# A change to a kernel

A Trainium2 kernel in raw Bass. Each change is traced through the code before it is run; then its result is given, and at the end why.

## The inputs

From the reference program:

~~~python
D_MODEL = 1024
BATCH = 1
SEQ = 512
DEPTH = 1
HEAD_DIM = 64
N_HEADS_A = 8
N_KV_A = 2
GROUP_A = N_HEADS_A // N_KV_A
N_HEADS_B = 8
WINDOW = 128
WIN_BLOCK = 128
T5_BUCKETS = 32
T5_MAX_DIST = 128
GRID_W = 64
NA_ROWS = 8
NA_COLS = 16
PEER_HEADS = 8
PEER_KEYS = 128
N_EXPERTS = PEER_KEYS * PEER_KEYS
PEER_QDIM = 256
PEER_HALF = PEER_QDIM // 2
PEER_TOPK = 16
PEER_CHUNK = 128
EPS = 1e-6
NEG = -1e30
W_QA = N_HEADS_A * HEAD_DIM
W_KVA = N_KV_A * HEAD_DIM
W_B = N_HEADS_B * HEAD_DIM
D_MIX = W_QA + W_B
D_IN = W_QA + 2 * W_KVA + 3 * W_B
IN_SPLITS = [W_QA, W_QA + W_KVA, W_QA + 2 * W_KVA, W_QA + 2 * W_KVA + W_B, W_QA + 2 * W_KVA + 2 * W_B]
A_Q_HEADS = 8
A_KV_HEADS = 2
A_GROUP = A_Q_HEADS // A_KV_HEADS
B_HEADS = 4
B_V_DIM = 2 * HEAD_DIM
A_Q = A_Q_HEADS * HEAD_DIM
A_KV = A_KV_HEADS * HEAD_DIM
B_QK = B_HEADS * 2 * HEAD_DIM
B_V = B_HEADS * B_V_DIM
MIX_WIDTH = A_Q + B_V
IN_WIDTH = A_Q + 2 * A_KV + 2 * B_QK + B_V
D_FF = 4 * D_MODEL
ROPE_THETA = 10000.0
def setup_inputs(seed=0):
    out = dict(first_inputs(seed))
    for name, value in second_inputs(seed + 1).items():
        if name != "x":
            out[name + "_2"] = value
    return out
def setup_inputs(seed=0):
    import zlib
    import numpy as np
    out = dict(_drawn_inputs(seed))
    spreads = {}
    factors = {'norm1_g': 4.501,
     'sink_a': 8.0,
     'out_norm_a': 4.168,
     'out_norm_b': 4.125,
     'a_q_norm_g_2': 8.0,
     'a_k_norm_g_2': 8.0,
     'b_q_norm_g_2': 5.29,
     'b_k_norm_g_2': 7.051,
     'lambda_q1_2': 5.926,
     'lambda_k1_2': 4.593,
     'lambda_q2_2': 4.564,
     'lambda_k2_2': 8.0}
    for name, (base, spread) in spreads.items():
        noise = np.random.default_rng([zlib.crc32(name.encode()), seed]).standard_normal(out[name].shape)
        drawn = base * np.exp(spread * noise) if base else spread * noise
        out[name] = __import__('jax').numpy.asarray(drawn.astype(out[name].dtype))
    for name, factor in factors.items():
        out[name] = (out[name] * factor).astype(out[name].dtype)
    return out
~~~

## The kernel

This version passes the check below. Parts that the changes do not touch are left out, as marked.

~~~python
from contextlib import ExitStack
import numpy as np
import concourse.bass as bass
from concourse import mybir
F32 = mybir.dt.float32
U32 = mybir.dt.uint32
BF16 = mybir.dt.bfloat16
F32R = mybir.dt.float32r
ALU = mybir.AluOpType
ACT = mybir.ActivationFunctionType
AX = mybir.AxisListType
D = 1024
S = 512
NT = 4
KB = 256
EPS = 1e-6
NEG = -1e30
LOW = -3.0e38
RING = 6
D_FF = 4096
LAMBDA_INIT = 0.8 - 0.6 * 1.0
class Lane:
    def __init__(self, sem, eng, serial=False):
        self.sem = sem
        self.eng = eng
        self.serial = serial
        self.count = 0
        self.waited = {}
    def wait(self, *tokens):
        for token in tokens:
            if token is None:
                continue
            if isinstance(token, list):
                self.wait(*token)
                continue
            sem, value = token
            if self.waited.get(sem.name, 0) < value:
                self.waited[sem.name] = value
                if self.eng is not None:
                    self.eng.wait_ge(sem, value)
    def do(self, fn, *waits, apart=False):
        self.wait(*waits)
        if self.serial and self.count and not apart:
            self.wait((self.sem, self.count))
        self.count += 1
        if self.eng is not None:
            fn(self.eng).then_inc(self.sem, 1)
        return (self.sem, self.count)
    def quiet(self, fn, *waits):
        self.wait(*waits)
        if self.eng is not None:
            fn(self.eng)
class Landing:
    def __init__(self, sem):
        self.sem = sem
        self.count = 0
    def load(self, lane, out, in_, *waits):
        lane.wait(*waits)
        self.count += 16
        if lane.eng is not None:
            lane.eng.dma_start(out, in_).then_inc(self.sem, 16)
        return (self.sem, self.count)
    def gather(self, lane, out, table, idx, *waits):
        lane.wait(*waits)
        self.count += 16
        if lane.eng is not None:
            lane.eng.indirect_dma_start(out, None, table, bass.IndirectOffsetOnAxis(ap=idx, axis=0)).then_inc(self.sem, 16)
        return (self.sem, self.count)
class Bank:
    def __init__(self, t):
        self.t = t
        self.drained = []
        self.held = False
N_DMA_SEMS = 64
ADA_PE = (1, 3, 5, 10, 11, 12, 13, 14, 15)
ADA_LATE = ADA_PE[3:]
PARTS = [(kb, 16) for kb in (36, 52, 92, 180)] + [(kb, 8) for kb in (60, 68, 76, 84, 92, 100, 108, 116, 124, 164, 172, 180, 188)]
def block_program(nc, a, out):
    with ExitStack() as ctx:
        sems = {n: ctx.enter_context(nc.semaphore(n)) for n in ("pe", "act", "dve", "pool")}
        dma_sems = [ctx.enter_context(nc.semaphore(f"dma{n}")) for n in range(N_DMA_SEMS)]
        parts = {}
        for kb, size in PARTS:
            with nc.sbuf_tensor(f"before{kb}_{size}", [128, kb * KB], F32):
                with nc.sbuf_tensor(f"part{kb}_{size}", [128, size * KB], F32R) as t:
                    parts[kb, size] = t[:, :]
        arena_t = ctx.enter_context(nc.sbuf_tensor("arena", [128, 196 * KB], F32))
        smalls_t = ctx.enter_context(nc.sbuf_tensor("smalls", [128, 8 * KB + 128], F32))
        uint_t = ctx.enter_context(nc.sbuf_tensor("uint", [128, 768], U32))
        psum = [ctx.enter_context(nc.psum_tensor(f"bank{n}", [128, 512], F32)) for n in range(8)]
        mem = (sems, dma_sems, arena_t[:, :], parts, smalls_t[:, :], uint_t[:, :], psum)
        block = ctx.enter_context(nc.Block())
        @block.sync
        def _(e):
            plan(a, out, mem, "sp", e)
        @block.scalar
        def _(e):
            plan(a, out, mem, "act", e)
        @block.vector
        def _(e):
            plan(a, out, mem, "dve", e)
        @block.gpsimd
        def _(e):
            plan(a, out, mem, "pool", e)
        @block.tensor
        def _(e):
            plan(a, out, mem, "pe", e)
def plan(a, out, mem, live, eng):
    sems, dma_sems, arena, parts, smalls, uint, psum = mem
    pe = Lane(sems["pe"], eng if live == "pe" else None)
    act = Lane(sems["act"], eng if live == "act" else None, serial=True)
    dve = Lane(sems["dve"], eng if live == "dve" else None, serial=True)
    pool = Lane(sems["pool"], eng if live == "pool" else None, serial=True)
    sp = Lane(None, eng if live == "sp" else None)
    names = [0]
    def landing():
        names[0] += 1
        return Landing(dma_sems[names[0] - 1])
    def at(kb, words):
        lo = int(kb * KB)
        return arena[:, lo:lo + words]
    banks = [Bank(t) for t in psum]
    turn = [0]
    def bank(among=(2, 3, 4, 5, 6, 7)):
        while True:
            turn[0] += 1
            b = banks[among[turn[0] % len(among)]]
            if not b.held:
                return b
    def hold():
        b = bank()
        b.held = True
        return b
    def release(b, t):
        b.held = False
        b.drained = [t]
    x = at(0, 4096).rearrange("p (i d) -> p i d", i=NT)
    slot = [at(16 + 4 * n, 1024) for n in range(5)]
    w_raw = [at(36 + 8 * n, 2048) for n in range(3)]
    ada_w = [at(108 + 8 * n, 2048).rearrange("p (k n) -> p k n", k=8) for n in range(8)]
    qz = at(124, 16 * 512).rearrange("p (m z t) -> p m z t", m=8, z=2)
    kT = at(156, 5 * 512).rearrange("p (m t) -> p m t", m=5)
    v1 = at(166, 4 * 640).rearrange("p (i n) -> p i n", i=NT)
    hT = [parts[kb, 16].rearrange("p (k t) -> p k t", k=8) for kb in (92, 180)]
    w_out = at(36, 8192).rearrange("p (k n) -> p k n", k=8)
    bias_a = at(68, 8 * 384).rearrange("p (h j) -> p h j", h=8)
    bias_b = [at(80 + 2 * n, 512) for n in range(4)]
    keysT = [at(84, 1024), at(104, 1024)]
    o = at(180, 4096).rearrange("p (i d) -> p i d", i=NT)
    prob = [at(108 + 2 * n, 512) for n in range(4)]
    probT = [at(116 + 2 * n, 512).rearrange("p (k q) -> p k q", k=4) for n in range(3)]
    junk = at(88, 1024)
    tmp = at(92, 1024)
    mixT = [at(96 + 4 * n, 1024).rearrange("p (k q) -> p k q", k=8) for n in range(2)]
    h2 = o
    w_q = at(108, 16 * 1024).rearrange("p (k n) -> p k n", k=8)
    score = at(68, 2048)
    cand = at(76, 2048)
    qry = [at(76 + 2 * n, 512) for n in range(2)]
    qryT = [at(80 + 2 * n, 512).rearrange("p (m t) -> p m t", m=4) for n in range(2)]
    ring = [at(kb, 2048) for kb in (36, 44, 52, 60, 88, 96)]
    used = [0]
    def small(words):
        lo = used[0]
        used[0] += words
        assert used[0] <= 8 * KB + 128
        return smalls[:, lo:lo + words]
    ident = small(128)
    eps = small(1)
    one = small(128)
    brow = [at(176 + n, 256) if n < 4 else at(24 + n, 256) for n in range(8)]
    c_col = small(8)
    c_tmp = small(8)
    late = small(1024)
    cb = late.rearrange("p (k n) -> p k n", k=8)
    half_q, half_1 = small(2), small(2)
    sink = small(8)
    gain_o = small(8)
    stats = small(64)
    mx = small(64).rearrange("p (i h) -> p i h", i=NT)
    nm = small(64).rearrange("p (i h) -> p i h", i=NT)
    rs = small(64).rearrange("p (i h) -> p i h", i=NT)
    iota = small(16)
    gate_w = [small(128) for _ in range(2)]
    z = small(128)
    zg = small(128)
    diag = [at(16 + 0.5 * n, 128) for n in range(3)]
    top_i = uint[:, 0:256]
    top_c = uint[:, 256:384]
    tmp_u = uint[:, 384:512]
    idx = [uint[:, 512:640], uint[:, 640:768]]
    l_const = landing()
    l_x = [landing() for _ in range(NT)]
    l_c = landing()
    t_c = l_c.load(sp, c_col, a["c"])
    t_x = [l_x[i].load(sp, x[:, i, :], a["x"][128 * i:128 * i + 128, :]) for i in range(NT)]
    l_g1 = landing()
    t_g1 = l_g1.load(sp, slot[0], a["norm1_g"].partition_broadcast(128))
    l_const.load(act, ident, a["ident"])
    l_const.load(act, iota, a["iota"].partition_broadcast(128))
    l_const.load(act, sink, a["sink"].partition_broadcast(128))
    t_const = l_const.load(act, gain_o, a["gain_o"])
    t_half = []
    for column, value in ((half_q, 0.125), (half_1, 1.0)):
        for n in (0, 1):
            t_half.append(dve.do(lambda e: e.memset(column[64 * n:64 * n + 64, n:n + 1], value)))
            t_half.append(dve.do(lambda e: e.memset(column[64 * n:64 * n + 64, 1 - n:2 - n], 0.0)))
    t_ones = [dve.do(lambda e: e.memset(one, 1.0)), dve.do(lambda e: e.memset(eps, EPS))]
    t = act.do(lambda e: e.activation(c_tmp, c_col, ACT.Exp, scale=-1.0), t_c)
    t = dve.do(lambda e: e.tensor_scalar(c_tmp, c_tmp, 1.0, None, ALU.add), t, t_c)
    t = dve.do(lambda e: e.reciprocal(c_tmp, c_tmp), t)
    t_cs = dve.do(lambda e: e.tensor_tensor(c_tmp, c_tmp, c_col, ALU.mult), t)
    t_cb = dve.do(lambda e: e.tensor_copy(cb, c_tmp.unsqueeze(2).to_broadcast([128, 8, 128])), t_cs)
    l_ada = [landing() for _ in range(8)]
    l_brow = [landing() for _ in range(8)]
    l_win = [landing() for _ in range(3)]
    ada_read = [None] * 8
    landed = {}
    def ada_place(n):
        return n % 8 if n < 16 else n % 2
    def load_ada(n):
        s = ada_place(n)
        cols = slice(256 * n, 256 * n + 256)
        tw = l_ada[s].load(sp, ada_w[s], a["w_ada"][:, cols].rearrange("(k p) n -> p k n", p=128), ada_read[s])
        tb = l_brow[s].load(sp, brow[s][0:1, :], a["b_ada"][:, cols], ada_read[s])
        landed[n] = [tw, tb]
    ada_sum = [at(32 + n, 256) for n in range(2)]
    sum_read = [None, None]
    summed = {}
    def ada_columns(n):
        s, v = ada_place(n), ada_sum[n % 2]
        t = dve.do(lambda e: e.tensor_scalar(v, ada_w[s][:, 0, :], c_tmp[:, 0:1], None, ALU.mult), landed[n], t_cs, sum_read[n % 2])
        for k in range(1, 8):
            t = dve.do(lambda e: e.scalar_tensor_tensor(v, ada_w[s][:, k, :], c_tmp[:, k:k + 1], v, ALU.mult, ALU.add), t)
        ada_read[s] = summed[n] = dve.do(lambda e: e.tensor_tensor(v[0:1, :], v[0:1, :], brow[s][0:1, :], ALU.add), t)
    def ada_total(n):
        b, s = bank(), ada_place(n)
        if n in ADA_PE:
            for k in range(8):
                pe.quiet(lambda e: e.matmul(b.t[:, 0:256], cb[:, k, :], ada_w[s][:, k, :], start=(k == 0), stop=False),
                         t_cb, landed[n], b.drained)
            ada_read[s] = pe.do(lambda e: e.matmul(b.t[:, 0:256], one[0:1, :], brow[s][0:1, :], start=False, stop=True), t_ones)
            return b, ada_read[s]
        sum_read[n % 2] = pe.do(lambda e: e.matmul(b.t[:, 0:256], one, ada_sum[n % 2], start=True, stop=True),
                                summed[n], t_ones, b.drained)
        return b, sum_read[n % 2]
    def shift_chunk(n, dst, free):
        b, t = ada_total(n)
        b.drained = [act.do(lambda e: e.activation(dst, b.t[:, 0:256], ACT.Copy), t, free)]
        return b.drained[0]
    def scale_chunk(n, gain, free):
        b, t = ada_total(n)
        b.drained = [dve.do(lambda e: e.scalar_tensor_tensor(gain, b.t[:, 0:256], 1.0, gain, ALU.add, ALU.mult), t, free)]
        return b.drained[0]
    H = [slice(0, 512), slice(512, 1024)]
    Q = [slice(256 * n, 256 * n + 256) for n in range(4)]
    for n in range(8):
        load_ada(n)
    win_v = a["w_in"].rearrange("(k p) n -> p k n", p=128)
    raw_read = [None] * 3
    win_land = {}
    def load_win(c):
        if c < 9:
            win_land[c] = l_win[c % 3].load(sp, w_raw[c % 3].rearrange("p (k n) -> p k n", k=8),
                                            win_v[:, :, 256 * c:256 * c + 256], raw_read[c % 3])
    for c in range(3):
        load_win(c)
    t_ada = []
    for n in range(9):
        if n < 8 and n not in ADA_PE:
            ada_columns(n)
        if n > 0:
            t_ada.append(shift_chunk(n - 1, slot[1][:, Q[n - 1]], None) if n < 5 else scale_chunk(n - 1, slot[0][:, Q[n - 5]], t_g1))
            load_ada(n + 7)
    def inverse_rms(ss, width, *waits):
        t = act.do(lambda e: e.activation(ss, ss, ACT.Sqrt, bias=eps, scale=1.0 / width), t_ones, *waits)
        return dve.do(lambda e: e.reciprocal(ss, ss), t)
    def inverse_rms_steps(ss, width, *waits):
        t = act.do(lambda e: e.activation(ss, ss, ACT.Sqrt, bias=eps, scale=1.0 / width), t_ones, *waits)
        yield
        return dve.do(lambda e: e.reciprocal(ss, ss), t)
    def sum_squares(src, scratch, dst, *waits):
        return act.do(lambda e: e.activation(scratch, src, ACT.Square, accum_out=dst), *waits)
    ss1 = stats[:, 0:4]
    for i in range(NT):
        t = sum_squares(x[:, i, :], slot[2], ss1[:, i:i + 1], t_x[i])
    t_r1 = inverse_rms(ss1, D, t)
    def transpose_blocks(src, n, copy_to, waits, lanes):
        done = []
        for f in range(0, n, 4):
            b = bank()
            m = min(4, n - f)
            for q in range(m):
                fn = lambda e, q=q: e.transpose(b.t[:, 128 * q:128 * q + 128], src[:, 128 * (f + q):128 * (f + q) + 128], ident)
                if q < m - 1:
                    pe.quiet(fn, waits, t_const, b.drained)
                else:
                    t = pe.do(fn, waits, t_const, b.drained)
            view = b.t[:, 0:128 * m].rearrange("p (k q) -> p k q", k=m)
            b.drained = [copy_to(f, m, view, t, lanes[(f // 4) % len(lanes)])]
            done += b.drained
        return done
    def copy(lane, dst, src, *waits):
        if lane is act:
            return act.do(lambda e: e.activation(dst, src, ACT.Copy), *waits)
        return dve.do(lambda e: e.tensor_copy(dst, src), *waits)
    def split(hi, lo, src, *waits, lane=dve):
        t = act.do(lambda e: e.activation(hi, src, ACT.Copy), *waits)
        return lane.do(lambda e: e.tensor_tensor(lo, src, hi.bitcast(F32), ALU.subtract), t, *waits)
    def product(out_ap, lhs, rhs, first, last_, waits, tell=False):
        pe.quiet(lambda e: e.matmul(out_ap, lhs[0], rhs[0], start=first, stop=False), waits)
        pe.quiet(lambda e: e.matmul(out_ap, lhs[0], rhs[1], start=False, stop=False))
        fn = lambda e: e.matmul(out_ap, lhs[1], rhs[0], start=False, stop=last_)
        if last_ or tell:
            return pe.do(fn)
        pe.quiet(fn)
    w_hi = [parts[60 + 8 * n, 8] for n in range(2)]
    w_lo = [parts[76 + 8 * n, 8] for n in range(2)]
    t_win, win_read = {}, [None] * 2
    def split_win(c):
        if c < 9:
            t_win[c] = raw_read[c % 3] = split(w_hi[c % 2], w_lo[c % 2], w_raw[c % 3], win_land[c], win_read[c % 2], lane=pool)
    split_win(0)
    hn = [slot[2], at(172, 1024)]
    t_hn_read = [None, None]
    t_hT, t_hn = [], {}
    for i in range(NT + 1):
        if i < NT:
            dst = hn[i % 2]
            t = dve.do(lambda e: e.scalar_tensor_tensor(dst, x[:, i, :], ss1[:, i:i + 1], slot[0], ALU.mult, ALU.mult),
                       t_r1, t_ada, t_x[i], t_hn_read[i % 2])
            t_norm1 = t_hn[i] = dve.do(lambda e: e.tensor_tensor(dst, dst, slot[1], ALU.add), t)
        if i > 0:
            cols = slice(128 * i - 128, 128 * i)
            t_hT += transpose_blocks(hn[(i - 1) % 2], 8, lambda f, m, view, t, lane: split(
                hT[0][:, f:f + m, cols], hT[1][:, f:f + m, cols], view, t), [t_hn[i - 1]], [act])
            t_hn_read[(i - 1) % 2] = (pe.sem, pe.count)
    l_g2 = landing()
    t_g2 = l_g2.load(sp, slot[0], a["norm2_g"].partition_broadcast(128), t_norm1)
    t_mod = [[], [], [], []]
    split_win(1)
    rest = [n for n in range(8, 24) if n not in ADA_LATE]
    def begin_ada():
        if rest:
            ada_columns(rest[0])
    def end_ada(n=None):
        if n is None:
            if not rest:
                return
            n = rest.pop(0)
        which = (n - 8) // 4
        dst, free = ((slot[2], t_hn_read), (slot[1], t_norm1), (slot[0], t_g2), (slot[3], t_ada))[which]
        fn = scale_chunk if which == 2 else shift_chunk
        t_mod[which].append(fn(n, dst[:, Q[n % 4]], free))
        following = n + 8 if n < 10 else n + 2 if n >= 16 else 24
        if following < 24:
            load_ada(following)
    t_q, t_k = [None] * 8, [None] * 5
    full = {}
    def drain(m):
        b, t = full.pop(m)
        if m < 4 or 5 <= m < 9:
            n = m if m < 4 else m - 1
            act.do(lambda e: e.activation(qz[:, n, 0, :], b.t[:, :], ACT.Copy, scale=half_q[:, 0:1]), t, t_half, ada_read[2:8])
            t_q[n] = act.do(lambda e: e.activation(qz[:, n, 1, :], b.t[:, :], ACT.Copy, scale=half_q[:, 1:2]))
            release(b, t_q[n])
        else:
            n = 0 if m == 4 else m - 8
            t_k[n] = copy(dve, kT[:, n, :], b.t[:, :], t, t_hn_read, ada_read[2:8])
            release(b, t_k[n])
    for c in range(9):
        if c > 0:
            split_win(c + 1)
        wv = [w[c % 2].rearrange("p (k n) -> p k n", k=8) for w in (w_hi, w_lo)]
        for m in (2 * c, 2 * c + 1):
            begin_ada()
            if m < 13:
                b = hold()
                for k in range(8):
                    t = product(b.t[:, :], [w[:, k, 128 * (m % 2):128 * (m % 2) + 128] for w in wv], [h[:, k, :] for h in hT],
                                k == 0, k == 7, [t_win[c], t_hT, b.drained])
                full[m] = b, t
                if m == 1:
                    for n in ADA_LATE:
                        end_ada(n)
                    drain(0)
                if m > 0:
                    drain(m)
            else:
                lo, wd, tiles = (128, 128, range(NT)) if m == 13 else (0, 256, (0, 1) if m % 2 == 0 else (2, 3))
                dst = 0 if m == 13 else 128 + 256 * (c - 7)
                for i in tiles:
                    b = bank()
                    for k in range(8):
                        t = product(b.t[:, 0:wd], [h[:, k, 128 * i:128 * i + 128] for h in hT], [w[:, k, lo:lo + wd] for w in wv],
                                    k == 0, k == 7, [t_win[c], t_hT, b.drained])
                    t_v = copy(act, v1[:, i, dst:dst + wd], b.t[:, 0:wd], t, t_hn_read, ada_read[2:8])
                    b.drained = [t_v]
            end_ada()
            if m % 2 == 0:
                load_win(c + 3)
        win_read[c % 2] = (pe.sem, pe.count)
    t_proj = (pe.sem, pe.count)
    assert not rest
    t_ada_read = ada_read + sum_read
    t_gate1, t_shift2, t_scale2, t_gate2 = t_mod
    l_wout, l_ba, l_keys = landing(), landing(), landing()
    t_ba = l_ba.load(sp, bias_a, a["bias_a"].rearrange("h p j -> p h j"), t_proj)
    t_wout = l_wout.load(act, w_out, a["w_out"].rearrange("(k p) n -> p k n", p=128), t_proj)
    l_bb = [landing() for _ in range(4)]
    bb_read = [None] * 4
    n_prob, n_probT = 4, 3
    prob_read = [t_ada_read] * n_prob
    probT_read = [t_ada_read] * n_probT
    acc_o = {}
    t_o = {}
    units = [(i, g, h) for i in range(NT) for g in (0, 1) for h in range(8)]
    def att_scores(u):
        i, g, h = units[u]
        lo, hi = (max(0, i - 1), min(NT - 1, i + 1)) if g == 0 else (0, NT - 1)
        nk = hi - lo + 1
# ... lines 422 to 425 left out
        else:
            m, km, par = 4 + h // 2, 1 + h // 2, h % 2
            s = h % 4
            landed_b = l_bb[s].load(sp, bias_b[s], a["bias_b"][h, 128 * i:128 * i + 128, :], bb_read[s], t_proj)
            bias = bias_b[s]
        b = bank()
        t = pe.do(lambda e: e.matmul(b.t[:, 0:128 * nk], qz[:, m, par, 128 * i:128 * i + 128],
                                     kT[:, km, 128 * lo:128 * hi + 128], start=True, stop=True),
                  t_q[m], t_k[km], b.drained)
        P = prob[u % n_prob][:, 0:128 * nk]
        c = 8 * g + h
        first = sink[:, h:h + 1] if g == 0 else LOW
        t = dve.do(lambda e: e.tensor_tensor_reduce(out=P, in0=b.t[:, 0:128 * nk], in1=bias, scale=1.0, scalar=first,
                                                    op0=ALU.add, op1=ALU.max, accum_out=mx[:, i, c:c + 1]),
                   t, landed_b, t_const, prob_read[u % n_prob])
        b.drained = [t]
# ... lines 442 to 445 left out
    def att_transpose(u, t):
        i, g, h = units[u]
        nk = (min(NT - 1, i + 1) - max(0, i - 1) + 1) if g == 0 else NT
        PT = probT[u % n_probT]
        tt = transpose_blocks(prob[u % n_prob], nk, lambda f, m, view, t, lane: copy(
            lane, PT[:, 0:m, :], view, t, probT_read[u % n_probT]), [t], [act if u % 2 else dve])
        prob_read[u % n_prob] = (pe.sem, pe.count)
        return tt
    def att_values(u, t):
# ... lines 455 to 461 left out
        PT = probT[u % n_probT]
        for q in range(nk):
            fn = lambda e, q=q: e.matmul(b.t[:, 64 * h:64 * h + 64], PT[:, q, :], v1[:, lo + q, c0:c0 + 64],
                                         start=(q == 0), stop=(q == nk - 1))
            w = [t, t_v, b.drained]
            tt = pe.do(fn, w) if q == nk - 1 else pe.quiet(fn, w)
        probT_read[u % n_probT] = tt
        if h == 7:
            cs = slice(8 * g, 8 * g + 8)
            if g == 0:
                te = dve.do(lambda e: e.tensor_tensor(nm[:, i, cs], sink, nm[:, i, cs], ALU.add), prob_done[u])
                te = act.do(lambda e: e.activation(nm[:, i, cs], nm[:, i, cs], ACT.Exp), te)
                te = dve.do(lambda e: e.tensor_tensor(rs[:, i, cs], rs[:, i, cs], nm[:, i, cs], ALU.add), te)
            else:
                te = prob_done[u]
# ... lines 477 to 488 left out
    def sums(i):
        for g in (0, 1):
            t = sum_squares(o[:, i, 512 * g:512 * g + 512], junk[:, 0:512], ss_o[:, i, g:g + 1], t_o[i, g], t_proj)
        return t
    def mix(i, t_ro):
        for g in (0, 1):
            part = o[:, i, 512 * g:512 * g + 512]
            t = act.do(lambda e: e.activation(part, part, ACT.Copy, scale=ss_o[:, i, g:g + 1]), t_ro)
        mT = mixT[i % 2]
        def scaled(f, m, view, t, lane):
            gain = gain_o[:, f:f + m].unsqueeze(2).to_broadcast([128, m, 128])
            return dve.do(lambda e: e.tensor_tensor(mT[:, f:f + m, :], view, gain, ALU.mult), t, mixT_read[i % 2], t_const)
        mixed[i] = transpose_blocks(o[:, i, :], 8, scaled, [t], [dve]), (pe.sem, pe.count)
    def project_out(i):
        tm, t_o_read = mixed[i]
        mT = mixT[i % 2]
        for half in (0, 1):
            b = hold()
            for k in range(8):
                fn = lambda e: e.matmul(b.t[:, :], mT[:, k, :], w_out[:, k, H[half]], start=(k == 0), stop=(k == 7))
                w = [tm, t_wout, b.drained]
                t = pe.do(fn, w) if k == 7 else pe.quiet(fn, w)
                if k % 2:
                    yield
            t = dve.do(lambda e: e.tensor_tensor(tmp[:, H[half]], b.t[:, :], slot[2][:, H[half]], ALU.mult), t, t_gate1, t_proj)
            release(b, t)
            t = dve.do(lambda e: e.tensor_tensor(x[:, i, H[half]], x[:, i, H[half]], tmp[:, H[half]], ALU.add), t)
        mixT_read[i % 2] = (pe.sem, pe.count)
        t_x1.append(t)
        t = sum_squares(x[:, i, :], junk, ss2[:, i:i + 1], t)
        yield
        t = yield from inverse_rms_steps(ss2[:, i:i + 1], D, t)
        t = dve.do(lambda e: e.scalar_tensor_tensor(h2[:, i, :], x[:, i, :], ss2[:, i:i + 1], slot[0], ALU.mult, ALU.mult),
                   t, t_scale2, t_o_read)
        yield
        t_h2[i] = dve.do(lambda e: e.tensor_tensor(h2[:, i, :], h2[:, i, :], slot[1], ALU.add), t, t_shift2)
        yield
    def outputs(tiles, t_ro):
        for i in tiles:
            if i not in mixed:
                mix(i, t_ro)
                yield
            if i + 1 in tiles:
                mix(i + 1, t_ro)
                yield
            yield from project_out(i)
    def inverse_rms_end(steps):
        try:
            next(steps)
        except StopIteration as end:
            return end.value
# ... lines 540 to 559 left out
    wq_v = a["w_query"].rearrange("(k p) n -> p k n", p=128)
    t_wq = [l_wq[n].load(sp, w_q[:, :, 512 * n:512 * n + 512], wq_v[:, :, 512 * n:512 * n + 512], t_att) for n in range(4)]
    t_keys = [l_keys.load(sp, keysT[n], a["keysT"][:, 1024 * n:1024 * n + 1024], t_att, bb_read) for n in (0, 1)][-1]
    for _ in first_out:
        pass
# ... lines 565 to 577 left out
    def top16(heads, t):
        t = [t] * len(heads)
        def each(fn):
            for n, head in enumerate(heads):
                t[n] = dve.do(lambda e: fn(e, *head), t[n], apart=n > 0)
        each(lambda e, src, v, ix: e.max(v[:, 0:8], src))
        yield
# ... lines 585 to 592 left out
    def choose(i, gathered):
# ... lines 594 to 598 left out
        def best(n, t):
            for h in (2 * n, 2 * n + 1):
                for t_b in top16([(score[:, 256 * h + 128 * half:256 * h + 128 * half + 128], top_v[:, h, half, :],
                                   ti_v[:, h, half, :]) for half in (0, 1)], t):
                    yield
                t = t_b
            t_best.append(t)
        behind = iter(())
        for n in range(4):
            b = hold()
            for k in range(8):
                fn = lambda e: e.matmul(b.t[:, :], h2T[:, k, :], w_q[:, k, 512 * n:512 * n + 512], start=(k == 0), stop=(k == 7))
                w = [tt, t_wq[n], b.drained]
                t = pe.do(fn, w) if k == 7 else pe.quiet(fn, w)
                next(behind, None)
                yield
# ... lines 615 to 624 left out
            for r in range(4):
                m = 4 * n + r
                fn = lambda e: e.matmul(b.t[:, 128 * r:128 * r + 128], qT[:, r, :],
                                        keysT[m // 8][:, 128 * (m % 8):128 * (m % 8) + 128], start=True, stop=True)
                w = [tqT, t_keys, b.drained]
                t = pe.do(fn, w) if r == 3 else pe.quiet(fn, w)
            qT_read[n % 2] = t
            t = copy(act, score[:, 512 * n:512 * n + 512], b.t[:, :], t, last["score"], t_att)
# ... lines 633 to 647 left out
        for lo in (0, 4):
            hs, cs = slice(lo, lo + 4), slice(16 * lo, 16 * lo + 64)
            t = dve.do(lambda e: e.tensor_tensor(c4[:, hs], in0[:, hs], in1[:, hs], ALU.add), t, qT_read)
            tf = dve.do(lambda e: e.tensor_copy(top_f[:, hs].rearrange("p h b k -> p (h b k)"), top_i[:, 32 * lo:32 * lo + 128]), t)
            yield
# ... lines 653 to 656 left out
            for half in (0, 1):
# ... lines 658 to 665 left out
                yield
                t = dve.do(lambda e: e.tensor_reduce(e_f[half][:, cs], hot[:, cs], AX.X, ALU.add), t)
                yield
            t = dve.do(lambda e: e.scalar_tensor_tensor(ci_f[:, cs], e_f[0][:, cs], 128.0, e_f[1][:, cs], ALU.mult, ALU.add), t)
            t_idx = dve.do(lambda e: e.tensor_copy(idx[i % 2][:, cs], ci_f[:, cs]), t, gathered)
            g = gw[:, hs]
# ... lines 672 to 674 left out
            t = act.do(lambda e: e.activation(g, g, ACT.Exp), t)
            t = dve.do(lambda e: e.tensor_reduce(red[:, hs], g, AX.X, ALU.add), t)
            t = dve.do(lambda e: e.reciprocal(red[:, hs], red[:, hs]), t)
            t = dve.do(lambda e: e.tensor_tensor(g, g, red[:, hs].unsqueeze(2).to_broadcast([128, 4, 16]), ALU.mult), t)
            ready[i].append((t_idx, t))
            yield
        last["score"] = t
# ... lines 682 to 689 left out
    def gather_tile(i, background):
# ... lines 691 to 693 left out
        def finish(j):
# ... lines 695 to 701 left out
            for half in (0, 1):
                fn = lambda e, half=half: e.matmul(acc[half].t[:, :], d, ring[r][:, 1024 + 512 * half:1536 + 512 * half],
                                                   start=(j == 0), stop=(j == 127))
                w = [td, t_landed, acc[half].drained]
                t = pe.do(fn, w) if half else pe.quiet(fn, w)
            diag_read[n % 3] = t
            ring_read[r] = [t, tz]
            last["gate"][i % 2] = td
            return t
        for j in range(128):
# ... lines 712 to 714 left out
            tz = dve.do(lambda e, r=r, j=j: e.tensor_tensor_reduce(
                out=zjunk, in0=ring[r][:, 0:1024], in1=h2[:, i, :], scale=1.0, scalar=0.0,
                op0=ALU.mult, op1=ALU.add, accum_out=z[:, j:j + 1]), tl, last.get("z"))
            landed_z[j] = (tl, tz)
            if j >= 1:
# ... lines 720 to 729 left out
    def after_gather(i, t_acc, z_last):
        t2 = slot[1]
        for half in (0, 1):
            t = dve.do(lambda e, half=half: e.tensor_tensor(t2[:, H[half]], acc[half].t[:, :], slot[3][:, H[half]], ALU.mult), t_acc, t_gate2, last.get("t2"))
            acc[half].drained = [t]
        t = dve.do(lambda e: e.tensor_tensor(x[:, i, :], x[:, i, :], t2, ALU.add), t)
        yield
        ssf = stats[:, 16 + i:17 + i]
        ssa = stats[:, 20 + i:21 + i]
        t = sum_squares(x[:, i, :], t2, ssf, t)
        t = inverse_rms(ssf, D, t)
        t = dve.do(lambda e: e.scalar_tensor_tensor(x[:, i, :], x[:, i, :], ssf, slot[2], ALU.mult, ALU.mult), t, t_fg)
        yield
        t = sum_squares(x[:, i, :], t2, ssa, t)
        t = inverse_rms(ssa, D, t)
        t = last["gains"] = dve.do(lambda e: e.scalar_tensor_tensor(t2, x[:, i, :], ssa, slot[4], ALU.mult, ALU.mult), t, t_ag)
        yield
        t_hT2[i] = transpose_blocks(t2, 8, lambda f, m, view, t, lane: copy(
# ... lines 748 to 750 left out
    def chain(*gens):
        for g in gens:
            yield from g
# ... lines 754 to 756 left out
    def project2(i):
        parts = []
        for lo, hi in ((0, 512), (512, 1024), (1024, 1536), (1536, 1792), (1792, 2304)):
            b = hold()
            for k in range(8):
                fn = lambda e: e.matmul(b.t[:, 0:hi - lo], hT2[i][:, k, :], w_in2[k][:, lo:hi], start=(k == 0), stop=(k == 7))
                w = [t_hT2[i], t_win2, b.drained]
                t = pe.do(fn, w) if k == 7 else pe.quiet(fn, w)
                yield
            for dst, c0, c1 in ((rqk[i], lo, min(hi, 1664)), (v2[i], max(lo, 1664), hi)):
                if c0 < c1:
                    d0 = c0 if dst is rqk[i] else c0 - 1664
                    t_part = copy(act, dst[:, d0:d0 + c1 - c0], b.t[:, c0 - lo:c1 - lo], t, t_chosen, t_raw_free)
            release(b, t_part)
            parts.append(t_part)
        t_v2.append(t_part)
        t_raw[i] = parts
        yield
# ... lines 775 to 784 left out
    ring_read = [[t_out1, t_h2, (dve.sem, dve.count)]] * RING
    t_fg = l_fg.load(act, slot[2], a["final_g"].partition_broadcast(128), t_x1)
    t_ag = l_ag.load(act, slot[4], a["attn_norm_g"].partition_broadcast(128), t_ada_read)
    t_acc = None
    for i in range(NT):
        work = []
        if i > 0:
            work.append(after_gather(i - 1, t_acc, last["z"]))
        if i == 0:
            work += [rest_of_0, choose(1, None)]
        elif i < 3:
            work.append(choose(i + 1, last["idx_read"]))
        else:
            work += [project2(0), project2(1), project2(2)]
        t_acc = gather_tile(i, chain(*work))
        if i == 2:
            t_chosen = [t for pair in ready[3] for t in pair] + [last["h2T"]]
            w2_v = a["w_in_2"].rearrange("(k p) n -> p k n", p=128)
            t_win2 = [l_win2.load(sp, w_in2[k], w2_v[:, k, :], t_chosen) for k in range(8)][-1]
    qz2 = at(36, 16 * 512).rearrange("p (m z t) -> p m z t", m=8, z=2)
    kT2 = at(88, 5 * 512).rearrange("p (m t) -> p m t", m=5)
    sq = slot[4]
    gain = at(24, 1664)
    rope = at(100.5, 512).rearrange("p (i c d) -> p i c d", i=NT, c=2)
# ... lines 809 to 813 left out
    t_projected = (pe.sem, pe.count)
    l_b2.load(sp, lam_v, a["lam"].partition_broadcast(128), t_chosen)
    l_b2.load(sp, subln, a["subln"].partition_broadcast(128), t_chosen)
    l_b2.load(sp, rope, a["rope"].rearrange("i p c d -> p i c d"), t_ring)
    for _ in after_gather(3, t_acc, last["z"]):
        pass
    t_gathered = [t_acc, last["z"], last["t2"], t_chosen]
    t_b2 = l_b2.load(sp, gain, a["gain_qk"].partition_broadcast(128), last["gains"])
    lam = stats[:, 24:26]
    rr = small(26)
    t_qk2 = []
    t_rope = {}
    def head_norms(i):
        qk = rqk[i]
        qk3 = qk.rearrange("p (h d) -> p h d", d=64)
        for lo, hi in ((0, 16), (16, 26)):
            part = sq[:, 0:64 * (hi - lo)]
            t = act.do(lambda e: e.activation(part, qk[:, 64 * lo:64 * hi], ACT.Square), t_raw[i], last["gains"], (dve.sem, dve.count))
            yield
            t = dve.do(lambda e: e.tensor_reduce(rr[:, lo:hi], part.rearrange("p (h d) -> p h d", d=64), AX.X, ALU.add), t)
            yield
        t = inverse_rms(rr, 64, t)
# ... lines 836 to 847 left out
        for part in range(4):
            d0, d1 = 16 * part, 16 * (part ^ 1)
            sin = rope[:, i, 1, d0:d0 + 16].unsqueeze(1).to_broadcast([128, 10, 16])
            t2 = dve.do(lambda e: e.tensor_tensor(rb[:, :, d0:d0 + 16], qa[:, :, d1:d1 + 16], sin, ALU.mult), t)
        t_rope[i] = dve.do(lambda e: e.tensor_tensor(qk[:, 512:1152], rot[0], rot[1], ALU.add), t1, t2)
        yield
    def place_heads(i):
        def place(f, m, view, t, lane):
            cols = slice(128 * i, 128 * i + 128)
            if f < 8:
                t1 = act.do(lambda e: e.activation(qz2[:, f:f + m, 0, cols], view, ACT.Copy, scale=half_1[:, 0:1]), t, t_half, t_ring)
                t2 = dve.do(lambda e: e.tensor_scalar(qz2[:, f:f + m, 1, cols], view, half_1[:, 1:2], None, ALU.mult), t1, t_half, t_ring)
                return [t1, t2]
            return copy(lane, kT2[:, f - 8:f - 8 + m, cols], view, t, t_ring)
        t_qk2.extend(transpose_blocks(rqk[i], 13, place, [t_rope[i]], [act, dve]))
    t_raw_free = t_gathered
# ... lines 864 to 872 left out
    for n in (0, 1):
        t = dve.do(lambda e, n=n: e.tensor_tensor_reduce(
            out=sq[:, 0:64], in0=lam_v[:, 128 * n:128 * n + 64], in1=lam_v[:, 128 * n + 64:128 * n + 128], scale=1.0, scalar=0.0,
            op0=ALU.mult, op1=ALU.add, accum_out=lam[:, n:n + 1]), t_b2)
    t = act.do(lambda e: e.activation(lam, lam, ACT.Exp), t)
    t = dve.do(lambda e: e.tensor_tensor(lam[:, 0:1], lam[:, 1:2], lam[:, 0:1], ALU.subtract), t)
    t_lam = dve.do(lambda e: e.tensor_scalar(lam[:, 0:1], lam[:, 0:1], -LAMBDA_INIT, None, ALU.add), t)
    neg_lam = lam[:, 0:1]
    for i in range(NT):
# ... lines 882 to 885 left out
    l_wo2, l_bias2 = landing(), landing()
    t_bias2 = l_bias2.load(sp, bias2, a["bias_2"].rearrange("h p j -> p h j"), t_proj2)
    t_wo2 = l_wo2.load(sp, w_out2, a["w_out_2"].rearrange("(k p) n -> p k n", p=128), t_proj2)
    t_mg = l_mg.load(sp, slot[2], a["mlp_norm_g"].partition_broadcast(128), t_rot)
    o2 = at(180, 4096).rearrange("p (i d) -> p i d", i=NT)
    prob = [at(kb, 512) for kb in (154, 156, 158, 160, 176, 178)]
# ... lines 892 to 899 left out
    def scores2(u):
        i, g, h = units2[u]
        out_p = []
        for c in ((0,) if g == 0 else (0, 1)):
            s = p_turn[0] % 6
            p_turn[0] += 1
            P = prob[s]
# ... lines 907 to 909 left out
            else:
                m, km, par, col = h, 1 + h, c, 8 + 2 * h + c
            t = pe.do(lambda e: e.matmul(b.t[:, :], qz2[:, m, par, 128 * i:128 * i + 128], kT2[:, km, :], start=True, stop=True),
                      t_qk2, b.drained)
            m_c, n_c, r_c = mx[:, i, col:col + 1], nm[:, i, col:col + 1], rs[:, i, col:col + 1]
# ... lines 915 to 938 left out
    def transpose2(u, st):
        s, t = st
        PT = probT[u % 3]
        tt = transpose_blocks(prob[s], 4, lambda f, m, view, t, lane: copy(
            lane, PT, view, t, probT_read[u % 3]), [t], [act if u % 2 else dve])
        prob_read[s] = (pe.sem, pe.count)
        return tt
    def values2(u, t, t_exp):
# ... lines 947 to 950 left out
        PT = probT[u % 3]
# ... lines 952 to 972 left out
    hn = [slot[1], slot[3], slot[4], slot[0]]
# ... lines 974 to 1035 left out
    def load_mlp(c):
        if c >= len(plan_mlp):
            return
        kind, half, n = plan_mlp[c]
        if kind == "up":
            dst, src = mlp_raw[c % 3].rearrange("p (k n) -> p k n", k=8), up_v[:, :, 256 * n:256 * n + 256]
        else:
            dst, src = mlp_raw[c % 3].rearrange("p (f n) -> p f n", f=4), down_v[:, 4 * n:4 * n + 4, H[half]]
        mlp_land[c] = l_mlp[c % 3].load(sp, dst, src, mlp_read[c % 3])
# ... lines 1045 to 1051 left out
    def turn3(i):
        cols = slice(128 * i, 128 * i + 128)
        t_hT3.extend(transpose_blocks(hn[i], 8, lambda f, m, view, t, lane: split(
            hT3[0][:, f:f + m, cols], hT3[1][:, f:f + m, cols], view, t, t_att2), [h3[i]], [act]))
    def split_chunk(c):
        t_split[c] = split(w_hi[c % 2], w_lo[c % 2], mlp_raw[c % 3], mlp_land[c], part_read[c % 2], t_rot)
        mlp_read[c % 3] = t_split[c]
        load_mlp(c + 3)
# ... lines 1060 to 1073 left out
    for g in (0, 1):
# ... lines 1075 to 1092 left out
        for half in (0, 1):
# ... lines 1094 to 1106 left out
            for i in range(NT):
# ... lines 1108 to 1110 left out
                if g == 1:
                    t_end = l_out.load(sp, out[128 * i:128 * i + 128, H[half]], x[:, i, H[half]], t)
    sp.wait(t_end)
def _bucket(rel):
    import math
    n = np.abs(rel)
    big = 8 + (np.log(np.maximum(n, 1).astype(np.float32) / np.float32(8)) / np.float32(math.log(16)) * np.float32(8)).astype(np.int32)
    return np.where(rel > 0, 16, 0) + np.where(n < 8, n, np.minimum(big, 15))
def _rope():
    half = 32
    t = np.arange(S)
    freq = (1.0 / (10000.0 ** (np.arange(0, half, 2, dtype=np.float32) / np.float32(half)))).astype(np.float32)
    ar = (t // 64).astype(np.float32)[:, None] * freq[None, :]
    ac = (t % 64).astype(np.float32)[:, None] * freq[None, :]
    cos = np.concatenate([np.cos(ar), np.cos(ar), np.cos(ac), np.cos(ac)], axis=1)
    sin = np.concatenate([-np.sin(ar), np.sin(ar), -np.sin(ac), np.sin(ac)], axis=1)
    return np.stack([cos, sin], axis=1).astype(np.float32).reshape(4, 128, 2, 64)
_PAIR = [64 * h + d for b in range(4) for h in (b, b + 4) for d in range(64)]
def _layout(i):
# ... lines 1130 to 1160 left out
    r["gain_qk"] = np.concatenate([np.tile(f[n][0], m) for n, m in (
# ... lines 1162 to 1168 left out
def kernel(**inputs):
    import concourse.bacc as _bacc
    from concourse.bass_utils import run_bass_kernel_spmd as _run
    nc = _bacc.Bacc("TRN2", target_bir_lowering=False, num_devices=1)
    arrays = _layout(inputs)
    aps = {n: nc.dram_tensor(f"in_{n}", v.shape, F32, kind="ExternalInput").ap() for n, v in arrays.items()}
    out = nc.dram_tensor("out_y", (S, D), F32, kind="ExternalOutput").ap()
    block_program(nc, aps, out)
    r = _run(nc, [{f"in_{n}": v for n, v in arrays.items()}], core_ids=[0])
    return r.results[0]["out_y"].reshape(1, S, D)
~~~

## The check

Each version is built for the chip and then run in the instruction-level simulator with its race detector on. The run must end, and the outputs must be finite and agree with the reference within bounds. A version can fail by a data race, a semaphore race, a deadlock, NaN or inf, wrong values, a read of memory that it has not written, or a refusal by the build. The simulator fills memory that was never written with NaN and refuses most reads of bytes that still belong to an earlier tile.

## Change 1, to the kernel above

~~~diff
--- before.py
+++ after.py
@@ -72,8 +72,7 @@
         self.drained = []
         self.held = False
 N_DMA_SEMS = 64
-ADA_PE = (1, 3, 5, 10, 11, 12, 13, 14, 15)
-ADA_LATE = ADA_PE[3:]
+ADA_PE = (1, 3, 5, 7, 8, 9, 10, 11)
 PARTS = [(kb, 16) for kb in (36, 52, 92, 180)] + [(kb, 8) for kb in (60, 68, 76, 84, 92, 100, 108, 116, 124, 164, 172, 180, 188)]
 def block_program(nc, a, out):
     with ExitStack() as ctx:
@@ -168,7 +167,7 @@
     ident = small(128)
     eps = small(1)
     one = small(128)
-    brow = [at(176 + n, 256) if n < 4 else at(24 + n, 256) for n in range(8)]
+    brow = [at(28 + n % 4, 256)[32 * (n // 4):32 * (n // 4) + 1, :] for n in range(8)]
     c_col = small(8)
     c_tmp = small(8)
     late = small(1024)
@@ -217,29 +216,31 @@
     ada_read = [None] * 8
     landed = {}
     def ada_place(n):
-        return n % 8 if n < 16 else n % 2
+        return n % 8 if n < 12 else n % 2
     def load_ada(n):
         s = ada_place(n)
         cols = slice(256 * n, 256 * n + 256)
         tw = l_ada[s].load(sp, ada_w[s], a["w_ada"][:, cols].rearrange("(k p) n -> p k n", p=128), ada_read[s])
-        tb = l_brow[s].load(sp, brow[s][0:1, :], a["b_ada"][:, cols], ada_read[s])
+        tb = l_brow[s].load(sp, brow[s], a["b_ada"][:, cols], ada_read[s])
         landed[n] = [tw, tb]
     ada_sum = [at(32 + n, 256) for n in range(2)]
     sum_read = [None, None]
     summed = {}
     def ada_columns(n):
         s, v = ada_place(n), ada_sum[n % 2]
+        r = 32 * (s // 4)
         t = dve.do(lambda e: e.tensor_scalar(v, ada_w[s][:, 0, :], c_tmp[:, 0:1], None, ALU.mult), landed[n], t_cs, sum_read[n % 2])
         for k in range(1, 8):
             t = dve.do(lambda e: e.scalar_tensor_tensor(v, ada_w[s][:, k, :], c_tmp[:, k:k + 1], v, ALU.mult, ALU.add), t)
-        ada_read[s] = summed[n] = dve.do(lambda e: e.tensor_tensor(v[0:1, :], v[0:1, :], brow[s][0:1, :], ALU.add), t)
+        ada_read[s] = summed[n] = dve.do(lambda e: e.tensor_tensor(v[r:r + 1, :], v[r:r + 1, :], brow[s], ALU.add), t)
     def ada_total(n):
         b, s = bank(), ada_place(n)
+        r = 32 * (s // 4)
         if n in ADA_PE:
             for k in range(8):
                 pe.quiet(lambda e: e.matmul(b.t[:, 0:256], cb[:, k, :], ada_w[s][:, k, :], start=(k == 0), stop=False),
                          t_cb, landed[n], b.drained)
-            ada_read[s] = pe.do(lambda e: e.matmul(b.t[:, 0:256], one[0:1, :], brow[s][0:1, :], start=False, stop=True), t_ones)
+            ada_read[s] = pe.do(lambda e: e.matmul(b.t[:, 0:256], one[r:r + 1, :], brow[s], start=False, stop=True), t_ones)
             return b, ada_read[s]
         sum_read[n % 2] = pe.do(lambda e: e.matmul(b.t[:, 0:256], one, ada_sum[n % 2], start=True, stop=True),
                                 summed[n], t_ones, b.drained)
@@ -263,15 +264,18 @@
         if c < 9:
             win_land[c] = l_win[c % 3].load(sp, w_raw[c % 3].rearrange("p (k n) -> p k n", k=8),
                                             win_v[:, :, 256 * c:256 * c + 256], raw_read[c % 3])
-    for c in range(3):
-        load_win(c)
+    load_win(0)
     t_ada = []
     for n in range(9):
         if n < 8 and n not in ADA_PE:
             ada_columns(n)
         if n > 0:
             t_ada.append(shift_chunk(n - 1, slot[1][:, Q[n - 1]], None) if n < 5 else scale_chunk(n - 1, slot[0][:, Q[n - 5]], t_g1))
-            load_ada(n + 7)
+            if n < 5:
+                load_ada(n + 7)
+    ada_first = list(ada_read)
+    load_win(1)
+    load_win(2)
     def inverse_rms(ss, width, *waits):
         t = act.do(lambda e: e.activation(ss, ss, ACT.Sqrt, bias=eps, scale=1.0 / width), t_ones, *waits)
         return dve.do(lambda e: e.reciprocal(ss, ss), t)
@@ -321,9 +325,10 @@
         if c < 9:
             t_win[c] = raw_read[c % 3] = split(w_hi[c % 2], w_lo[c % 2], w_raw[c % 3], win_land[c], win_read[c % 2], lane=pool)
     split_win(0)
-    hn = [slot[2], at(172, 1024)]
+    hn = [at(176, 1024), at(172, 1024)]
     t_hn_read = [None, None]
     t_hT, t_hn = [], {}
+    t_mod = [[], [], [], []]
     for i in range(NT + 1):
         if i < NT:
             dst = hn[i % 2]
@@ -335,26 +340,25 @@
             t_hT += transpose_blocks(hn[(i - 1) % 2], 8, lambda f, m, view, t, lane: split(
                 hT[0][:, f:f + m, cols], hT[1][:, f:f + m, cols], view, t), [t_hn[i - 1]], [act])
             t_hn_read[(i - 1) % 2] = (pe.sem, pe.count)
+            t_mod[0].append(shift_chunk(i + 7, slot[2][:, Q[i - 1]], t_r1))
+    load_ada(12)
+    load_ada(13)
     l_g2 = landing()
     t_g2 = l_g2.load(sp, slot[0], a["norm2_g"].partition_broadcast(128), t_norm1)
-    t_mod = [[], [], [], []]
     split_win(1)
-    rest = [n for n in range(8, 24) if n not in ADA_LATE]
+    rest = list(range(12, 24))
     def begin_ada():
         if rest:
             ada_columns(rest[0])
-    def end_ada(n=None):
-        if n is None:
-            if not rest:
-                return
+    def end_ada():
+        if rest:
             n = rest.pop(0)
-        which = (n - 8) // 4
-        dst, free = ((slot[2], t_hn_read), (slot[1], t_norm1), (slot[0], t_g2), (slot[3], t_ada))[which]
-        fn = scale_chunk if which == 2 else shift_chunk
-        t_mod[which].append(fn(n, dst[:, Q[n % 4]], free))
-        following = n + 8 if n < 10 else n + 2 if n >= 16 else 24
-        if following < 24:
-            load_ada(following)
+            which = (n - 8) // 4
+            dst, free = (None, (slot[1], t_norm1), (slot[0], t_g2), (slot[3], ada_first))[which]
+            fn = scale_chunk if which == 2 else shift_chunk
+            t_mod[which].append(fn(n, dst[:, Q[n % 4]], free))
+            if n + 2 < 24:
+                load_ada(n + 2)
     t_q, t_k = [None] * 8, [None] * 5
     full = {}
     def drain(m):
@@ -380,12 +384,7 @@
                     t = product(b.t[:, :], [w[:, k, 128 * (m % 2):128 * (m % 2) + 128] for w in wv], [h[:, k, :] for h in hT],
                                 k == 0, k == 7, [t_win[c], t_hT, b.drained])
                 full[m] = b, t
-                if m == 1:
-                    for n in ADA_LATE:
-                        end_ada(n)
-                    drain(0)
-                if m > 0:
-                    drain(m)
+                drain(m)
             else:
                 lo, wd, tiles = (128, 128, range(NT)) if m == 13 else (0, 256, (0, 1) if m % 2 == 0 else (2, 3))
                 dst = 0 if m == 13 else 128 + 256 * (c - 7)
~~~

### Trace

1. The diff, hunk by hunk.
 - ADA_PE becomes (1, 3, 5, 7, 8, 9, 10, 11), and ADA_LATE is gone.
 - brow[0..7] moves from KB 176..179 and 28..31 to KB 28..31 twice: partition 0 for n<4, partition 32 for n>=4.
 - ada_place folds to n % 2 from n=12 instead of n=16.
 - load_ada, ada_columns and ada_total use the one-row brow[s], with r = 32 * (s // 4).
 - Only load_win(0) stays before the prologue loop. load_ada(8..11) are issued in it, ada_first snapshots ada_read, and load_win(1) and (2) follow.
 - hn[0] moves from slot[2] to KB 176..179.
 - Chunks 8..11 are added in the norm loop, followed by load_ada(12) and (13).
 - rest becomes 12..23, end_ada loads n+2, and slot[3] is guarded by ada_first.
 - drain(m) is called directly.

2. Row operands. For s=4..7, r=32. For n=4, `v[r:r+1, :]` and `brow[s]` both start at partition 32, so the two SBUF inputs share a quadrant. The ones matmul then sums all partitions, so adding the bias in row 32 gives the same column total as row 0. For n=5 and 7, `one[r:r+1, :]` and `brow[s]` both start at partition 32, an allowed row start. `one` is memset over 128 partitions, and t_ones is waited on. The shapes are [1,128] and [1,256] into 256 PSUM columns. These operands are legal and written.

3. First prologue trips. At n=1, shift_chunk(0) sets sum_read[0], and load_ada(8) waits ada_read[0], the DVE token of summed[0]. At n=2, ada_total(1) sets ada_read[1] to a PE token before load_ada(9) waits on it. At n=4, load_ada(11) waits the PE token of chunk 3. Trips 5..8 load nothing. brow[0] and brow[4] share KB 28 but lie on partitions 0 and 32, so their bytes are disjoint. Each landing semaphore is reused only after a reader that waited for its previous count. No fault appears here.

4. Does hn[0] at KB 176..179 meet anything? Nothing earlier occupies that area now that brow has left. hn[1] is 172..175, v1 ends at 176, and hT[1] starts at 180. v1 copies wait t_hn_read. This placement closes.

5. Chunks 8..11. For i=1..4, `shift_chunk(i + 7, slot[2][:, Q[i - 1]], t_r1)` writes slot[2]. Its former content is the sum_squares scratch, written by ACT before t_r1. The matmuls wait landed[n], and they set ada_read[0..3] to PE tokens. load_ada(12) then waits the token of 8, and load_ada(13) that of 9. The qz, kT and v1 writers wait `ada_read[2:8]`, which now includes chunks 10 and 11. This also closes.

6. The m loop. rest has 12 entries, so m=0..11 process chunks 12..23 and `assert not rest` holds. At m=0, ada_columns(12) waits landed[12] and sum_read[0]. After hold(), drain(m) releases the same bank, with its drained token set to the drain copy. Banks and counts agree.

7. Destinations in end_ada. For 12..15, slot[1] is free after t_norm1; its last readers are DVE adds, which t_norm1 covers. For 16..19, slot[0] waits t_g2. For 20..23, the destination is slot[3], KB 28..31 over all 128 partitions. Question: is a brow row still in use there? brow[0] is KB 28 partition 0 and brow[1] is KB 29 partition 0, and `n % 2` keeps exactly these two active for n>=12. Before the change they were at KB 176 and 177, outside slot[3].

8. Chunk 20 at m=8. which = 3 and Q[0] is columns 0..255, so `act.do(... activation(dst, b.t[:, 0:256], ACT.Copy)` writes KB 28 on every partition. Its waits are the PE token sum_read[0] and ada_first. Since 20 + 2 < 24, `load_ada(22)` follows. s=0, so `l_brow[s].load(sp, brow[s], ..., ada_read[s])` writes KB 28 partition 0. The only new wait is ada_read[0], the DVE token of summed[20].

9. Does anything order those two writes? The ACT copy comes after the PE matmul, which comes after summed[20]. The DMA needs only summed[20]. SP's other recent waits are earlier ada_read tokens and raw_read of past w_in splits, none of which follows the ACT copy for chunk 20. In the other direction, the ACT copy waits no brow landing of chunk 22. ada_first is the snapshot from the prologue and names neither. Thus DMA 22 and the ACT copy write the same 1 KiB of partition 0 with no edge between them. The Trainium skill's overview page says engines run independently and meet only through semaphores, so list order gives no protection.

10. The same pair reappears one chunk later. Chunk 21 writes Q[1], KB 29, by ACT, while load_ada(23) writes brow[1], KB 29 partition 0, after only summed[21]. Also, ada_columns(22) on DVE reads brow[0] after landed[22] and sum_read[0] (the PE matmul of 20), but not after the ACT copy of 20. That is a read against an unordered write.

11. Q[2] and Q[3] of slot[3] (KB 30, 31). brow[2] and brow[3] were last read by PE for chunks 10 and 11. The later PE matmuls of 22 and 23 follow them in order, and their tokens gate the ACT writes, so those quarters are safe. brow[4..7] readers are in ada_first, and DMA 8..11 landed before their matmuls.

12. Consequence beyond ordering. If the ACT copy lands first, partition 0 of gate2 holds raw b_ada values in columns 0..511. If the DMA lands first, chunk 22's bias can be overwritten. Either way the numbers would be bad, but the unordered pair is met earlier, at chunk 20, on every schedule.

13. Weighing. Row operands, hn placement, semaphore reuse and bank handling hold. The forecast is a data race between the slot[3] copy of chunk 20 and the bias load of chunk 22, with wrong values only as its later effect.

Verdict before the run: it fails with a data race (chance of passing: 3 in 100).

### Result

The version failed with a data race.

~~~text
RaceCondition: Single-core race (core 0)
WRITE(arena) without proper synchronization with prior op WRITE(arena) that updates dma15 to 128, but this WRITE only waited on dma15 >= 112. The prior op is SDMA packets on HWDGE queue of SP (qSPDynamicHW) engines 0 (#59 on engine 0).
Prior Instruction I-131 :  SP DMACopy out=[dt.float32@arena_set+7168:[[50176, 1], [1, 256]]] in=[dt.float32@in_b_ada_set+5632:[[256, 1], [1, 256]]] queue=qSPDynamicHW mode=Copy oob_is_err=True cce_op=AluOpType.bypass single_packet=False ant_dge_precooked=True  update:S[dma15]+=16
Current Instruction I-466 : ACT Activation wait:S[act]>=48 out=[dt.float32@arena_set+7168:[[50176, 128], [1, 256]]] in=[dt.float32@bank4_set:[[512, 128], [1, 256]], 0, 1, 0] func=ActivationFunctionType.Copy  update:S[act]++1
~~~

## Trying a fix

Steps 7 to 9 already found this. Prior I-131 is the bias load of chunk 22: source 5632 = 22 * 256, the eighth `brow[0]` load, dma15 = 128; 112 is chunk 20's. Current I-466 is the ACT copy into KB 28 (7168 = 28 * 256). Rows in use need bytes outside slot[3].

~~~diff
--- before.py
+++ after.py
@@ -168,5 +168,5 @@
     eps = small(1)
     one = small(128)
-    brow = [at(28 + n % 4, 256)[32 * (n // 4):32 * (n // 4) + 1, :] for n in range(8)]
+    brow = [at((34, 35, 30, 31)[n % 4], 256)[32 * (n // 4):32 * (n // 4) + 1, :] for n in range(8)]
     c_col = small(8)
     c_tmp = small(8)
~~~

Chunks 12 to 23 use only brow[0] and brow[1], now KB 34 and 35, so the loads of 22 and 23 miss slot[3]. Those KB lie beyond ada_sum (32, 33) and below w_raw (36); slot[4]'s load waits t_ada_read. Rows at KB 30 and 31 have earlier readers ordered before the gate copies. Partitions and semaphore counts stay unchanged. The remaining risk is a second hidden race or an unprinted user of KB 34 or 35. Chance of passing: 88 in 100.

The patched version passed the check.

The run confirms that no other fault the check can see is left in the patched version; it was not run on a chip. The patch cures the fault by separate bytes and adds no wait. Separate bytes were not strictly needed, as the try says: gate copies that waited for the last reads of the biases of chunks 22 and 23 would be safe too. A wait of those two loads for the gate copies would order the writes but leave raw bias values in gate2. It also moves `brow[1]`, so chunks 21 and 23 are mended. It gives up keeping all bias rows in slot[3]: rows 0, 1, 4 and 5 now borrow slot[4]'s area until `t_ada_read`. The printed lines show no further place to mend.

## Why change 1 failed

The rule, from the checker message: a write must be ordered after any earlier write of the same bytes. Before the change, `brow[0]` and `brow[1]` lay at KB 176 and 177, so the bias loads of chunks 22 and 23 and the gate copies shared no bytes and needed no edge.

A chip is exposed too. The Trainium skill's overview page says engines synchronise only through semaphores, so the bias DMA can land over gate2, or the copy can spoil a bias not yet read (not run).

The trace in hindsight. The forecast was right, and by the real cause. Steps 7 to 9 decided it, naming the chunk 20 copy and the chunk 22 bias load that the message reports.

Step 12 is false in "Either way the numbers would be bad". If DMA 22 lands, `ada_columns(22)` reads `brow[0]` and only then the ACT copy writes, both values are right.

The result settles the question of step 9. The mirrored pair of chunks 21 and 23 and the unordered read in step 10 were not reported by a run. The patched version has neither, since `brow[0]` and `brow[1]` lie at KB 34 and 35. No step rested on left-out lines.

To carry over. When small staging rows are moved into a larger buffer that is filled late, list every later reload of those rows and check that each reload and its last read are ordered before the write that fills the buffer, or that the reload comes only after the filled bytes are no longer needed. A snapshot such as `ada_first` covers only the uses before it.
